# A change to a kernel

A Trainium2 kernel in raw Bass. Each change is traced through the code before it is run; then its result is given, and at the end why.

## The inputs

From the reference program:

~~~python
D_MODEL = 1024
BATCH = 1
SEQ = 256
DEPTH = 2
MEM_LEN = 256
HEAD_DIM = 128
A_HEADS = 8
B_HEADS = 8
A_WIDTH = A_HEADS * HEAD_DIM
B_WIDTH = B_HEADS * HEAD_DIM
EVEN_WIDTH = A_WIDTH + B_WIDTH
EVEN_IN = 3 * A_WIDTH + 3 * B_WIDTH + EVEN_WIDTH
C_WIDTH = D_MODEL
C_BLOCKS = 8
C_BLOCK_DIM = C_WIDTH // C_BLOCKS
CONV_WIDTH = 4
RG_C = 8.0
D_HEADS = 8
D_WIDTH = D_HEADS * HEAD_DIM
ODD_WIDTH = C_WIDTH + D_WIDTH
ODD_IN = C_WIDTH + 3 * D_WIDTH + ODD_WIDTH
HGRN_CHUNK = 32
RET_CHUNK = 64
MOBA_BLOCK = 256
MOBA_TOPK = 3
MOBA_QCHUNK = 16
ROPE_THETA = 500000.0
ROPE_DIM = HEAD_DIM // 4
RET_THETA = 10000.0
XA_HEADS = 4
XA_HEAD_DIM = 128
XA_WIDTH = XA_HEADS * XA_HEAD_DIM
N_EVEN = (DEPTH + 1) // 2
N_ODD = DEPTH // 2
EPS = 1e-6
kernel_name = 'hybrid_hgrn2_moba_rglru_retention'
~~~

The reference program's inputs, by name, type and shape:

~~~text
x: float32 [1, 256, 1024]
mem: float32 [1, 256, 1024]
positions: int32 [1, 256]
hgrn_lb_logits: float32 [3, 1024]
ev_norm: float32 [1, 1024]
ev_w_in: float32 [1, 1024, 8192]
ev_hgrn_gain: float32 [1, 1024]
ev_w_out: float32 [1, 2048, 1024]
od_norm: float32 [1, 1024]
od_w_in: float32 [1, 1024, 6144]
od_conv_w: float32 [1, 4, 1024]
od_conv_b: float32 [1, 1024]
od_rg_wa: float32 [1, 8, 128, 128]
od_rg_ba: float32 [1, 1024]
od_rg_wx: float32 [1, 8, 128, 128]
od_rg_bx: float32 [1, 1024]
od_rg_lambda: float32 [1, 1024]
od_ret_gain: float32 [1, 1024]
od_ret_bias: float32 [1, 1024]
od_w_out: float32 [1, 2048, 1024]
xa_norm: float32 [2, 1024]
xa_mem_norm: float32 [2, 1024]
xa_wq: float32 [2, 1024, 512]
xa_wkv: float32 [2, 1024, 1024]
xa_wo: float32 [2, 512, 1024]
final_norm: float32 [1024]
~~~

## The kernel

This version passes the check below. Parts that the changes do not touch are left out, as marked.

~~~python
from contextlib import ExitStack
import numpy as np
import concourse.bass as bass
from concourse import mybir
F32 = mybir.dt.float32
F32R = mybir.dt.float32r
I32 = mybir.dt.int32
ALU = mybir.AluOpType
ACT = mybir.ActivationFunctionType
AX_X = mybir.AxisListType.X
P = 128
S = 256
D = 1024
KC = D // P
T = S // P
HG = 4
EPS = 1e-6
# ... lines 18 to 36 left out
SLABS = []
# ... lines 38 to 45 left out
for _g in range(2):
    SLABS += [("D", "q", "F", _g), ("D", "k", "F", _g), ("D", "v", "T", _g), ("D", "z", "F", _g)]
SLABS += [("OUT1", (0, 0), "T", 0), ("OUT1", (0, 1), "T", 0), ("OUT1", (1, 0), "T", 0), ("OUT1", (1, 1), "T", 0)]
SLABS += [("XA1", "v", "T", 0), ("XA1", "q", "F", 0), ("XA1", "o", "W", 0)]
NSLAB = len(SLABS)
# ... lines 51 to 54 left out
for _n, (_stage, _part, _kind, _g) in enumerate(SLABS):
    if _stage[:3] == "OUT" and _part[0] == 1:
        TURN[_n] = TURN[_n - 2]
    else:
        TURN[_n] = _t
        _t += 2 if _kind == "W" or (_stage[:2] == "XA" and _part == "q") else 1
ROW_SLABS = [n for n, (_stage, _part, _kind, _g) in enumerate(SLABS)
             if _kind == "T" and not (_stage[:3] == "OUT" and _part[0] == 0)]
def hybrid_trunk(nc, I, out):
    with ExitStack() as ctx:
        def sb(name, shape, dt=F32):
            return ctx.enter_context(nc.sbuf_tensor(name, shape, dt))
        def sem(name):
            return ctx.enter_context(nc.semaphore(name))
# ... lines 69 to 73 left out
        y_hi = sb("y_hi", [P, 2 * KC, S], F32R)
        y_lo = sb("y_lo", [P, 2 * KC, S], F32R)
        x_sb = sb("x_residual", [P, T, D])
        memT = sb("memT", [P, KC, S])
        W = sb("work", [P, 6, 1024])
# ... lines 79 to 81 left out
        junk = sb("junk", [P, 1024])
# ... lines 83 to 101 left out
        st = sb("stats", [P, 64])
        def wview(i, n=1):
            return W[:, i:i + n, :].rearrange("p a b -> p (a b)")
# ... lines 105 to 108 left out
        rope_tmp = junk[:, :].rearrange("p (h t) -> p h t", h=4)
        fgain = wview(1)
        kx = scan_mask[:, :].rearrange("p (h t) -> p h t", h=4)
        proj = [ctx.enter_context(nc.psum_tensor(f"proj{i}", [P, 512], F32)) for i in range(4)]
        head = [ctx.enter_context(nc.psum_tensor(f"head{i}", [P, 512], F32)) for i in range(4)]
# ... lines 114 to 127 left out
        fgain_landed = sem("fgain_landed")
        out_landed = sem("out_landed")
# ... lines 130 to 154 left out
        x_added = sem("x_added")
        last_filled = sem("last_filled")
# ... lines 157 to 188 left out
        xf_ready = sem("xf_ready")
        gates_psum = sem("gates_psum")
        rgate_ready = sem("rgate_ready")
        igate_ready = sem("igate_ready")
        decay_ready = sem("decay_ready")
        one_minus = sem("one_minus")
        root_ready = sem("root_ready")
        root_used = sem("root_used")
# ... lines 197 to 210 stand in the diff
            return W[:, i, :].rearrange("p (h r c) -> p h r c", h=4, r=4)
        def param(name, k):
            c = PARAM_AT[name] + k
            return prm[:, c:c + 1]
        def dram_slab(n):
            stage, part, kind, g = SLABS[n]
            if stage in ("A", "B"):
                col = {"A": "qfi", "B": "qkv"}[stage].find(part) * D + 3 * D * (stage == "B")
                if part == "z":
                    col = 6 * D + D * (stage == "B")
                return I["ev_w_in"][0][:, col + 512 * g:col + 512 * g + 512].rearrange("(k p) n -> p k n", p=P)
            if stage in ("C", "D"):
                col = {"x": 0, "q": D, "k": 2 * D, "v": 3 * D, "z": 4 * D + D * (stage == "D")}[part]
                return I["od_w_in"][0][:, col + 512 * g:col + 512 * g + 512].rearrange("(k p) n -> p k n", p=P)
            if stage in ("OUT0", "OUT1"):
                w = I["ev_w_out" if stage == "OUT0" else "od_w_out"][0]
                kh, c = part
                return w[D * kh:D * kh + D, 512 * c:512 * c + 512].rearrange("(k p) n -> p k n", p=P)
# ... lines 229 to 235 left out
        def raw_quarter(n, q):
# ... lines 237 to 242 left out
            pair, half = (q // 2, q % 2) if n == NSLAB - 1 else (q % 2, q // 2)
            return r.rearrange("p (k c) -> p k c", k=4)[:, 2 * pair:2 * pair + 2, 512 * half:512 * half + 512]
        def ring_quarter(ring, n, q):
            return ring[:, q, :].rearrange("p (k c) -> p k c", k=KC if SLABS[n][2] == "F" else 2)
        def bank(n, u, half=0):
            return proj[2 * ((TURN[n] + half) % 2) + u]
        def free_of(n, u, half=0):
            return bank_free[2 * ((TURN[n] + half) % 2) + u]
        def filled(eng, n, u, half=0):
# ... lines 252 to 255 left out
            eng.wait_ge(quarter_used, 4 * n + (2 * u + 2 if kind == "F" else 2 * half + 2 if kind == "W" else 4))
# ... lines 257 to 260 left out
        def turned_at(k):
            return head[k % 4][:, S * (k // 4):S * (k // 4) + S]
# ... lines 263 to 268 left out
        def _(sp):
            for t in range(T):
                sp.dma_start(x_sb[:, t, :], I["x"][0][P * t:P * t + P, :]).then_inc(x_landed[t], 16)
            def first_quarter(q):
                sp.dma_start(raw_quarter(0, q), dram_slab(0)[:, :, P * q:P * q + P]).then_inc(first_landed[q], 16)
            for q in range(4):
                first_quarter(q)
            for n in range(1, NSLAB):
                if n == 2:
                    sp.dma_start(const[:], I["shape_constants"]).then_inc(pos_landed, 16)
                    sp.dma_start(memT[:, 0, :].bitcast(I32), I["positions"].broadcast_to([P, S])).then_inc(pos_landed, 16)
                if n >= 2:
                    sp.wait_ge(lo_ready, 4 * (n - 1))
                if n == slab("B", "z", 0):
                    sp.dma_start(mem_rows, I["mem"][0].rearrange("(t p) d -> p t d", p=P)).then_inc(mem_landed, 16)
                if n == slab("C", "x", 0):
                    for m, name in enumerate(("od_rg_wa", "od_rg_wx")):
                        for g in range(2):
                            sp.dma_start(rg_w[:, 2 * g + m], I[name][0][4 * g:4 * g + 4].rearrange(
                                "h i j -> i h j")).then_inc(rg_landed[g], 16)
                sp.dma_start(raw[:, n % 2, :].rearrange("p (k c) -> p k c", k=4 if SLABS[n][2] == "W" else KC),
                             dram_slab(n)).then_inc(w_landed[n % 2], 16)
            sp.wait_ge(turned, 4 * 5)
            sp.dma_start(fgain, I["final_norm"].rearrange("(a d) -> a d", a=1).broadcast_to([P, D])
                         ).then_inc(fgain_landed, 16)
# ... lines 294 to 302 stand in the diff
            pool.memset(ident[:], 0.0)
            pool.drain()
            pool.affine_select(out=ident[:], in_=ident[:], compare_op=ALU.not_equal, fill=1.0, base=0,
                               pattern=[[-1, P]], channel_multiplier=1)
            pool.memset(avg[:], 1.0 / P)
            pool.drain().then_inc(masks_ready, 1)
            for name, rows in PARAM_ROWS[1:]:
                src = I[name]
                src = (src.rearrange("(k p) -> k p", p=P) if len(src.shape) == 1 else
                       src.rearrange("a (k p) -> (a k) p", p=P) if len(src.shape) == 2 else
                       src.rearrange("a b (k p) -> (a b k) p", p=P))
                r = PARAM_AT[name]
                t = r // P
                pool.dma_start(prm_rows[r - P * t:r - P * t + rows, t, :], src).then_inc(prm_landed, 16)
# ... lines 317 to 338 left out
            def y_low(i):
                G = i % 4
                pool.wait_ge(y_hi_ready, i + 1 + 2 * (i >= 4))
                pool.tensor_tensor(y_lo[:, 4 * G:4 * G + 4, :], y_src(i), y_hi[:, 4 * G:4 * G + 4, :].bitcast(F32),
# ... lines 343 to 364 left out
                pool.tensor_tensor(xf, blocks(5), blocks(5), ALU.mult).then_inc(a_squared, 1)
            keys_carried(0)
            y_low(0)
            keys_carried(1)
            for i in range(1, 4):
                y_low(i)
            rg_products(0)
            y_low(4)
# ... lines 373 to 388 stand in the diff
                n, q = divmod(4 * n + q + 3, 4)
                if n >= NSLAB:
                    return
                if n == 0:
                    act.wait_ge(first_landed[q], 16)
                elif q == 0:
                    act.wait_ge(w_landed[n % 2], 16 * ((n + 1) // 2))
                if n >= 1:
                    act.wait_ge(quarter_used, 4 * (n - 1) + q + 1)
                act.activation(ring_quarter(w_hi, n, q), raw_quarter(n, q), ACT.Copy).then_inc(hi_ready, 1)
            def square_half(i, src, c):
                if i > 1 and c == 0:
                    act.wait_ge(inv_ready, i - 1)
                for t in range(T):
                    act.drain()
                    last = act.activation(junk[:, 0:512], src[:, t, 512 * c:512 * c + 512], ACT.Square,
                                          accum_out=st[:, 2 * c + t:2 * c + t + 1])
                last.then_inc(sumsq, 1)
            def root(i):
                act.wait_ge(inv_ready, i)
                act.activation(st[:, 6:8], st[:, 4:6], ACT.Sqrt).then_inc(rstd_ready, 1)
            def xT_high(i, j0, gain, gk):
                for k in range(KC):
# ... lines 412 to 415 left out
                    act.activation(xT_hi[:, k, :], turned_at(k), ACT.Copy,
                                   scale=param(gain, gk + k)).then_inc(xT_hi_ready, 1)
            def mn_high(layer):
                for k in range(KC):
                    act.activation(y_hi[:, k, :], memT[:, k, :], ACT.Copy,
                                   scale=param("xa_mem_norm", KC * layer + k)).then_inc(mn_hi_ready, 1)
            def silu(n):
                i = {"A": 0, "B": 2, "C": 4, "D": 6}[SLABS[n][0]] + SLABS[n][3]
# ... lines 424 to 426 left out
                for u in range(2):
                    act.activation(zs[:, 2 * u:2 * u + 2, :], bank(n, u)[:].rearrange("p (h t) -> p h t", h=2),
# ... lines 429 to 431 left out
            def copy_bank(n, u, dst, s):
                filled(act, n, u)
                act.activation(dst, bank(n, u)[:], ACT.Copy).then_inc(s, 1)
# ... lines 435 to 438 left out
            def y_high(i):
                G = i % 4
                act.wait_ge(y_ready, i + 1)
                act.activation(y_hi[:, 4 * G:4 * G + 4, :], y_src(i), ACT.Copy).then_inc(y_hi_ready, 1)
            def row_factor(t):
                act.wait_ge(x_landed[t], 16)
                act.drain()
                act.activation(junk[:], x_sb[:, t, :], ACT.Square, accum_out=st[:, t:t + 1])
                act.drain()
                act.activation(st[:, 4 + t:5 + t], st[:, t:t + 1], ACT.Sqrt, scale=1.0 / D,
                               bias=st[:, 60:61]).then_inc(row_root, 1)
            act.dma_start(prm_rows[0:KC, 0, :], I["ev_norm"].rearrange("a (k p) -> (a k) p", p=P)
                          ).then_inc(gain_landed, 16)
            act.preload_act_table(ACT.Sqrt)
# ... lines 453 to 456 left out
            act.activation(prm[:, 0:KC], proj[2][:, 0:KC], ACT.Copy).then_inc(prm_ready, 1)
# ... lines 458 to 465 left out
            act.activation(prm[:, KC:], proj[2][:, KC:N_ROWS], ACT.Copy).then_inc(prm_ready, 1)
# ... lines 467 to 469 left out
            act.activation(soft[:, 2, :], soft[:, 1, :], ACT.Exp, scale=-1.0).then_inc(soft_exp, 1)
            def squares_a(g):
                for u in range(2):
                    act.wait_ge(o_psum, 2 * g + u + 1)
                    act.activation(W[:, 5, 512 * u:512 * u + 512], head[u][:], ACT.Square).then_inc(o_square, 1)
            def rstd_a(g):
                for u in range(2):
                    act.wait_ge(ms_psum, 2 * g + u + 1)
                    act.activation(W[:, 5, 512 * u:512 * u + 512], head[2 + u][:], ACT.Ln, bias=st[:, 60:61])
                act.drain()
                act.activation(wview(5), wview(5), ACT.Exp, scale=-0.5).then_inc(o_rstd, 1)
            def forget_gate(f, g, u):
                filled(act, f, u)
                act.activation(W[:, 0, 512 * u:512 * u + 512], bank(f, u)[:], ACT.Sigmoid).then_inc(f_sig, 1)
                act.drain().then_inc(free_of(f, u), 1)
            def stage_a(g):
# ... lines 486 to 504 left out
                act.activation(wview(0), wview(2), ACT.Exp, scale=-1.0).then_inc(exps_ready, 1)
# ... lines 506 to 522 left out
            def softmax_exp(i, h, moba):
                act.wait_ge(row_max, i)
                for t in range(T):
# ... lines 526 to 530 left out
                    src = pr if moba else head[h][:, 256 * t:256 * t + 256]
                    act.activation(pr, src, ACT.Exp, bias=st[:, 24 + c:25 + c], scale=SCALE,
                                   accum_out=st[:, 32 + c:33 + c]).then_inc(probs, 1)
            def turn_rows_packed(n, u, w, s):
# ... lines 535 to 537 left out
                for h in range(2):
                    a = 64 * u + 32 * h
                    act.activation(packed[a:a + 32, 2 * w, :], bank(n, u)[0:32, S * h:S * h + S], ACT.Copy)
                copy_bank(n, u, W[:, w, 512 * u:512 * u + 512], s)
            def stage_b(g):
# ... lines 543 to 574 left out
                if g:
                    for j in range(4):
                        act.wait_ge(turned, 4 + j + 1)
                        act.activation(memT[:, j:KC:4, :], head[j][:].rearrange("p (k t) -> p k t", k=2),
                                       ACT.Copy).then_inc(memT_ready, 1)
# ... lines 580 to 592 left out
            def cross_high(layer, u):
                act.wait_ge(o_psum, 8 + 2 * layer + (4 if layer else 0) + u + 1)
                act.activation(y_hi[:, KC + 2 * u:KC + 2 * u + 2, :], head[u][:].rearrange("p (h t) -> p h t", h=2),
                               ACT.Copy).then_inc(y_hi_ready, 1)
            def query(nq, h):
                act.wait_ge(quarter_used, 4 * nq + h + 1)
                act.activation(blocks(0)[:, h, :], bank(nq, h % 2, h // 2)[:, 0:S], ACT.Copy).then_inc(q_rows, 1)
# ... lines 600 to 659 left out
            def norm_high(i):
                act.preload_act_table(ACT.Sqrt)
                act.wait_ge(x_added, 4 * (i - 1))
                square_half(i, x_sb, 1)
                root(i)
            def out_stage(name, layer, i):
# ... lines 666 to 689 left out
                act.wait_ge(x_added, 4 * (i - 1) - 2)
# ... lines 691 to 693 left out
            def wo_stage(no, i):
                for q in range(4):
# ... lines 696 to 698 left out
                    if q == 3:
                        act.wait_ge(x_added, 4 * (i - 1) - 2)
# ... lines 701 to 720 left out
            def gate(g, m):
# ... lines 722 to 724 left out
                for h in range(4):
                    if h % 2 == 0:
                        act.wait_ge(gates_psum, 4 * g + 2 * m + h // 2 + 1)
                    last = act.activation(blocks(3 + m)[:, h, :], head[2 * m + h // 2][:, S * (h % 2):S * (h % 2) + S],
                                          ACT.Sigmoid, bias=param(name, 4 * g + h))
                last.then_inc(s, 1)
            def decays(g):
# ... lines 732 to 734 left out
                for h in range(4):
                    act.activation(blocks(5)[:, h, :], blocks(3)[:, h, :], ACT.Exp,
                                   scale=soft[:, 7, 4 * g + h:4 * g + h + 1])
            def tanhs(g):
                act.drain()
                for h in range(4):
                    last = act.activation(blocks(3)[:, h, :], blocks(3)[:, h, :], ACT.Tanh,
                                          scale=soft[:, 6, 4 * g + h:4 * g + h + 1])
                last.then_inc(decay_ready, 1)
            def root_c(g):
                act.wait_ge(one_minus, g + 1)
                act.activation(wview(3), wview(3), ACT.Sqrt).then_inc(root_ready, 1)
            def stage_c(g):
                cx, z = slab("C", "x", g), slab("C", "z", g)
                cxp = wview(0, 2)[:, 0:4 * (S + 3)].rearrange("p (h t) -> p h t", h=4)
                def rows(u):
# ... lines 751 to 753 left out
                    act.activation(cxp[:, 2 * u:2 * u + 2, 3:S + 3], bank(cx, u)[:].rearrange("p (h t) -> p h t", h=2),
                                   ACT.Copy).then_inc(cx_ready, 1)
# ... lines 756 to 779 left out
            def rstd_d(g):
                for u in range(2):
                    act.wait_ge(ms_psum, 4 + 2 * g + u + 1)
                    act.activation(W[:, 4, 512 * u:512 * u + 512], head[2 + u][:], ACT.Ln, bias=st[:, 60:61])
                act.drain()
                act.activation(wview(4), wview(4), ACT.Exp, scale=-0.5).then_inc(o_rstd, 1)
            def dm(g, h):
# ... lines 787 to 789 left out
                act.activation(dmask[:, h, :], dist[:], ACT.Exp, scale=const[:, C_LOG_G + i:C_LOG_G + i + 1],
                               bias=st[:, 61:62]).then_inc(dmask_ready, 1)
            def swap_halves(n, u):
                filled(act, n, u)
                for a, b in ((0, 64), (64, 0)):
                    last = act.activation(rope_tmp[a:a + 64, 2 * u:2 * u + 2, :],
                                          bank(n, u)[b:b + 64, :].rearrange("p (h t) -> p h t", h=2), ACT.Copy)
                last.then_inc(halves_swapped, 1)
            def stage_d(g):
                q, k, v, z = (slab("D", c, g) for c in "qkvz")
# ... lines 800 to 807 left out
                else:
                    silu(slab("D", "z", 0))
# ... lines 810 to 847 left out
                for u in range(2):
                    act.wait_ge(o_psum, 10 + 2 * g + u + 1)
                    act.activation(W[:, 5, 512 * u:512 * u + 512], head[u][:], ACT.Square).then_inc(o_square, 1)
                act.preload_act_table_set("natural_log_exp_and_others")
            stage_c(0)
            stage_c(1)
            stage_d(0)
            stage_d(1)
# ... lines 856 to 884 stand in the diff
                n, q = divmod(4 * n + q + 3, 4)
                if n >= NSLAB:
                    return
                dve.wait_ge(hi_ready, 4 * n + q + 1)
                dve.tensor_tensor(ring_quarter(w_lo, n, q), raw_quarter(n, q),
                                  ring_quarter(w_hi, n, q).bitcast(F32), ALU.subtract).then_inc(lo_ready, 1)
            def rstd(i, wait=True):
                dve.wait_ge(sumsq, 2 * (i + 1))
                dve.tensor_tensor(st[:, 4:6], st[:, 0:2], st[:, 2:4], ALU.add)
                dve.drain()
                dve.tensor_scalar(st[:, 4:6], st[:, 4:6], 1.0 / D, EPS, ALU.mult, ALU.add)
                dve.drain()
                dve.reciprocal(st[:, 4:6], st[:, 4:6]).then_inc(inv_ready, 1)
                if wait:
                    dve.wait_ge(rstd_ready, i + 1)
            def norm_rows(i, src, dst, factor=True):
                if factor:
# ... lines 902 to 904 left out
                for c in range(2):
                    for t in range(T):
                        last = dve.tensor_scalar(dst[:, t, 512 * c:512 * c + 512], src[:, t, 512 * c:512 * c + 512],
                                                 st[:, 6 + t:7 + t], None, ALU.mult)
# ... lines 909 to 915 left out
            def mn_low(layer, use, ks):
                for k in ks:
                    dve.wait_ge(mn_hi_ready, KC * use + k + 1)
                    dve.scalar_tensor_tensor(out=y_lo[:, k, :], in0=memT[:, k, :],
                                             scalar=param("xa_mem_norm", KC * layer + k),
                                             in1=y_hi[:, k, :].bitcast(F32),
                                             op0=ALU.mult, op1=ALU.subtract).then_inc(mn_lo_ready, 1)
            def add_turn(n, c, half=0):
                for t in range(T):
                    filled(dve, n, t, half)
                    dve.tensor_tensor(x_sb[:, t, 512 * c:512 * c + 512], bank(n, t, half)[:],
                                      x_sb[:, t, 512 * c:512 * c + 512], ALU.add).then_inc(x_added, 1)
                dve.drain().then_inc(free_of(n, 0, half), 1)
                dve.nop().then_inc(free_of(n, 1, half), 1)
            dve.memset(st[:, 60:61], EPS)
            dve.memset(st[:, 61:62], float(np.log(SCALE)))
# ... lines 932 to 939 left out
            for t in range(T):
                dve.wait_ge(row_root, t + 1)
                dve.reciprocal(st[:, 6 + t:7 + t], st[:, 4 + t:5 + t])
                dve.drain()
                for c in range(2):
                    dve.tensor_scalar(mem_rows[:, t, 512 * c:512 * c + 512], x_sb[:, t, 512 * c:512 * c + 512],
                                      st[:, 6 + t:7 + t], None, ALU.mult).then_inc(row_normed, 1)
# ... lines 947 to 969 left out
            dve.tensor_tensor(lbp[:, 3, :], lbp[:, 0, :], lbp[:, 1, :], ALU.add)
            dve.drain()
            dve.tensor_tensor(lbp[:, 3, :], lbp[:, 3, :], lbp[:, 2, :], ALU.add)
# ... lines 973 to 977 left out
            dve.tensor_scalar(lbp[:, 5, :], lbp[:, 4, :], -1.0, 1.0, ALU.mult, ALU.add)
            dve.drain()
            def angles():
# ... lines 981 to 991 left out
                dve.tensor_scalar(kk, sn, float(1 / (2 * np.pi)), ROUND, ALU.mult, ALU.add)
# ... lines 993 to 995 left out
                for c in (TWO_PI_A, TWO_PI_B, TWO_PI_C):
                    dve.scalar_tensor_tensor(out=sn, in0=kk, scalar=-c, in1=sn, op0=ALU.mult, op1=ALU.add)
                    dve.drain()
                dve.tensor_scalar(cs, sn, float(np.pi / 2), None, ALU.add)
# ... lines 1000 to 1002 left out
                dve.tensor_tensor(cs, cs, kk, ALU.add)
                dve.drain()
                dve.tensor_scalar(trig[:], trig[:], PI_IN, -PI_IN, ALU.min, ALU.max).then_inc(angles_ready, 1)
            def softplus():
                dve.wait_ge(soft_exp, 1)
                e, s, s2, p = (soft[:, j, :] for j in (2, 3, 4, 5))
                dve.tensor_scalar(s, e, 2.0, None, ALU.add)
# ... lines 1010 to 1018 left out
                for c in (13, 11, 9, 7, 5, 3):
                    dve.scalar_tensor_tensor(out=p, in0=p, scalar=1.0 / c, in1=s2, op0=ALU.add, op1=ALU.mult)
                    dve.drain()
                dve.scalar_tensor_tensor(out=p, in0=p, scalar=1.0, in1=s, op0=ALU.add, op1=ALU.mult)
                dve.tensor_scalar(soft[:, 0, :], soft[:, 0, :], 0.0, None, ALU.max)
                dve.drain()
                dve.scalar_tensor_tensor(out=p, in0=p, scalar=2.0, in1=soft[:, 0, :], op0=ALU.mult, op1=ALU.add)
# ... lines 1026 to 1032 left out
            def forget(g, u):
                dve.wait_ge(f_sig, 2 * g + u + 1)
                for h in (2 * u, 2 * u + 1):
                    dve.tensor_scalar(blocks(0)[:, h, :], blocks(0)[:, h, :], lbp[:, 5, 4 * g + h:4 * g + h + 1],
                                      lbp[:, 4, 4 * g + h:4 * g + h + 1], ALU.mult, ALU.add)
# ... lines 1038 to 1046 left out
            def stage_a(g):
# ... lines 1048 to 1058 left out
                dve.tensor_scalar(wview(1), wview(0), -1.0, 1.0, ALU.mult, ALU.add).then_inc(f_ready, 1)
# ... lines 1060 to 1104 left out
                for h in range(4):
                    dve.wait_ge(att_psum, 4 * g + h + 1)
                    dve.copy_predicated(att[:, h, :], seen[:], head[h][:, 0:3 * P]).then_inc(att_ready, 1)
                ahead(z, 2)
                ahead(z, 3)
            def rope_moba(w, ready, done, cnt, n, q):
# ... lines 1111 to 1122 left out
                last.then_inc(done, 1)
            def softmax_max(i, h, moba):
                dve.wait_ge(scores, i)
                if moba:
                    for t in range(T):
# ... lines 1128 to 1130 left out
                        dve.tensor_tensor_reduce(out=sc, in0=head[h][:, a:b], in1=causal[:, a:b], scale=1.0,
                                                 scalar=3 * NEG, op0=ALU.add, op1=ALU.max,
                                                 accum_out=st[:, 16 + c:17 + c])
# ... lines 1134 to 1286 left out
            norm_rows(3, x_sb, W[:, 0:2, :])
# ... lines 1288 to 1290 left out
            def conv(g, u):
# ... lines 1292 to 1295 left out
                for h in (2 * u, 2 * u + 1):
                    dve.tensor_scalar(xf[:, h, :], cxp[:, h, 0:S], param("od_conv_w", 4 * g + h),
                                      param("od_conv_b", 4 * g + h), ALU.mult, ALU.add)
                for j in range(1, 4):
                    dve.drain()
                    for h in (2 * u, 2 * u + 1):
                        last = dve.scalar_tensor_tensor(out=xf[:, h, :], in0=cxp[:, h, j:j + S],
                                                        scalar=param("od_conv_w", KC * j + 4 * g + h),
                                                        in1=xf[:, h, :], op0=ALU.mult, op1=ALU.add)
                last.then_inc(xf_ready, 1)
            def one_minus_a2(g):
                dve.wait_ge(a_squared, g + 1)
                dve.scalar_tensor_tensor(out=blocks(3), in0=conv_out(g), scalar=1.0, in1=blocks(3), op0=ALU.add,
                                         op1=ALU.mult).then_inc(one_minus, 1)
                dve.memset(blocks(5)[:, :, 0:1], 0.0)
            def gated_c(g):
# ... lines 1312 to 1315 left out
                dve.tensor_tensor_scan(row, wview(5), wview(4), 0.0, ALU.mult, ALU.add).then_inc(h_ready, 1)
# ... lines 1317 to 1338 left out
            def rope_full(n, u, w, done, i):
                dve.wait_ge(halves_swapped, i)
                src = bank(n, u)[:].rearrange("p (h t) -> p h t", h=2)
                dst = blocks(w)[:, 2 * u:2 * u + 2, :]
                tmp = rope_tmp[:, 2 * u:2 * u + 2, :]
                dve.tensor_tensor(dst, src, trig[:, 0:1, :].broadcast_to([P, 2, S]), ALU.mult)
                dve.tensor_tensor(tmp, tmp, trig[:, 1:2, :].broadcast_to([P, 2, S]), ALU.mult)
                dve.drain().then_inc(free_of(n, u), 1)
                dve.tensor_tensor(dst, dst, tmp, ALU.add).then_inc(done, 1)
            def gated_d(g):
# ... lines 1349 to 1351 left out
                for h in range(4):
                    dve.scalar_tensor_tensor(out=blocks(2)[:, h, :], in0=head[h // 2][:, S * (h % 2):S * (h % 2) + S],
# ... lines 1354 to 1357 left out
                for h in range(4):
                    last = dve.scalar_tensor_tensor(out=blocks(2)[:, h, :], in0=blocks(2)[:, h, :],
                                                    scalar=param("od_ret_bias", 4 * g + h), in1=zs[:, h, :],
                                                    op0=ALU.add, op1=ALU.mult)
                last.then_inc(y_ready, 1)
            def decayed(g, hs):
                for h in hs:
# ... lines 1365 to 1367 left out
                    dve.tensor_tensor(att[:, h, :], head[h][:, 0:384], dmask[:, h, :], ALU.mult).then_inc(att_ready, 1)
            def centred_rows(n, t):
                filled(dve, n, t)
                src = bank(n, t)[:].rearrange("p (h d) -> p h d", h=4)
                dve.tensor_reduce(v_sum[:, t, :, 0], src, AX_X, ALU.add)
                dve.drain()
                dve.scalar_tensor_tensor(out=v_sb[:, t, :].rearrange("p (h d) -> p h d", h=4),
                                         in0=v_sum[:, t, :, :].broadcast_to([P, 4, P]), scalar=-1.0 / P, in1=src,
                                         op0=ALU.mult, op1=ALU.add).then_inc(v_ready, 1)
                dve.drain().then_inc(free_of(n, t), 1)
            def stage_d(g):
                q, k, v, z = (slab("D", c, g) for c in "qkvz")
# ... lines 1380 to 1397 left out
                ahead(v, 2)
                ahead(v, 3)
                centred_rows(v, 0)
                centred_rows(v, 1)
                ahead(z, 0)
                decayed(g, (0, 1, 2, 3))
                if g == 0:
                    gated_c(1)
# ... lines 1406 to 1428 stand in the diff
            stage_c(1)
            stage_d(0)
# ... lines 1431 to 1450 stand in the diff
                pe.wait_ge(hi_ready, 4 * n + q + 1)
                pe.wait_ge(lo_ready, 4 * n + q + 1)
            def take_bank(n, u, half=0):
                before = (TURN[n] + half) // 2
                if before >= 1:
                    pe.wait_ge(free_of(n, u, half), before)
            def quarter_f(n, q, x_hi=xT_hi, x_lo=xT_lo, norm=None, four_banks=False, ks=range(KC)):
                if four_banks:
                    u, half, col = q % 2, q // 2, 0
                    if ks[0] == 0:
                        take_bank(n, u, half)
                else:
                    u, half, col = q // 2, 0, S * (q % 2)
# ... lines 1464 to 1466 left out
                dst = bank(n, u, half)[:, col:col + S]
                wh, wl = ring_quarter(w_hi, n, q), ring_quarter(w_lo, n, q)
                for k in ks:
                    if norm is not None:
                        pe.wait_ge(xT_lo_ready, KC * norm + k + 1)
                    pe.matmul(dst, wh[:, k, :], x_hi[:, k, :], start=(k == 0), stop=False)
                    pe.matmul(dst, wh[:, k, :], x_lo[:, k, :], start=False, stop=False)
                    last = pe.matmul(dst, wl[:, k, :], x_hi[:, k, :], start=False, stop=(k == KC - 1))
                if ks[-1] == KC - 1:
                    last.then_inc(quarter_used, 1)
            def quarter_t(n, q, x_hi, x_lo, k0, half=0, start=True, stop=True):
                first = start and (q % 2 == 0 if SLABS[n][2] == "W" else q == 0)
                final = stop and (q % 2 == 1 if SLABS[n][2] == "W" else q == 3)
                if first:
                    for t in range(T):
                        take_bank(n, t, half)
                split_ready(n, q)
                wh, wl = ring_quarter(w_hi, n, q), ring_quarter(w_lo, n, q)
                for t in range(T):
                    dst = bank(n, t, half)[:]
                    tok = slice(P * t, P * t + P)
                    for k in range(2):
                        pe.matmul(dst, x_hi[:, k0 + k, tok], wh[:, k, :], start=first and k == 0, stop=False)
                        pe.matmul(dst, x_lo[:, k0 + k, tok], wh[:, k, :], start=False, stop=False)
                        last = pe.matmul(dst, x_hi[:, k0 + k, tok], wl[:, k, :], start=False, stop=final and k == 1)
                    if t == 0 and final and SLABS[n][2] == "T":
                        last.then_inc(first_tile_filled, 1)
                last.then_inc(quarter_used, 1)
            def last_products(q, t):
                n, pair, half = NSLAB - 1, q // 2, q % 2
                if pair == 0:
# ... lines 1498 to 1512 stand in the diff
            def slab_t(n, qs=range(4), x=(xT_hi, xT_lo), k0=0, start=True, stop=True):
                for q in qs:
                    quarter_t(n, q, x[0], x[1], k0 + 2 * q, start=start, stop=stop)
            def turn_rows(src, norm):
                pe.wait_ge(normed, 2 * norm)
                for b in range(4):
                    for k in (b, b + 4):
                        for t in range(T):
                            last = pe.transpose(turned_at(k)[:, P * t:P * t + P], src[:, t, P * k:P * k + P], ident[:])
# ... lines 1522 to 1537 left out
            def first_quarter_products(n):
                take_bank(n, 0)
                pe.wait_ge(hi_ready, 1)
                dst = bank(n, 0)[:, 0:S]
                wh, wl = ring_quarter(w_hi, n, 0), ring_quarter(w_lo, n, 0)
                for k in range(KC):
                    pe.wait_ge(xT_lo_ready, k + 1)
                    pe.matmul(dst, wh[:, k, :], xT_hi[:, k, :], start=(k == 0), stop=False)
                    pe.matmul(dst, wh[:, k, :], xT_lo[:, k, :], start=False, stop=False)
                pe.wait_ge(first_lo, 1)
                for k in range(KC):
                    last = pe.matmul(dst, wl[:, k, :], xT_hi[:, k, :], start=False, stop=(k == KC - 1))
# ... lines 1550 to 1566 left out
            def mean_square_a(g):
                for u in range(2):
                    pe.wait_ge(o_square, 2 * g + u + 1)
                    pe.matmul(head[2 + u][:], avg[:], W[:, 5, 512 * u:512 * u + 512], start=True, stop=True
                              ).then_inc(ms_psum, 1)
            def stage_a(g):
# ... lines 1573 to 1588 left out
                for h in range(4):
                    for t in range(T):
                        c = S * h + P * t
                        pe.matmul(head[h][:, S * t:S * t + P], W[:, 0, c:c + P], W[:, 4, c:c + P],
# ... lines 1593 to 1596 left out
                for h in range(4):
                    for t in range(T):
                        pe.matmul(head[h][0:64, S * t + 64:S * t + P], pairs(1)[:, h, 2 * t, :],
                                  pairs(1)[:, h, 2 * t + 1, :], start=True, stop=True)
                for h in range(4):
                    c = S * h
                    pe.matmul(head[h][:, P:S], W[:, 2, c:c + P], W[:, 2, c + P:c + S], start=True, stop=True
# ... lines 1604 to 1608 left out
            def values_out(h, spans):
                dst = head[h // 2][:, S * (h % 2):S * (h % 2) + S]
                for j, (t, a, w, src) in enumerate(spans):
                    last = pe.matmul(dst[:, a:a + w], v_sb[:, t, P * h:P * h + P], src, start=(j == 0),
                                     stop=(j == len(spans) - 1), skip_group_check=True)
                return last
            def turn_probs_b(g):
                for h in range(4):
                    pe.wait_ge(probs_norm, 4 * g + h + 1)
                    for c in range(3):
                        last = pe.transpose(head[h][:, P * c:P * c + P],
# ... lines 1620 to 1629 left out
            def stage_b(g):
# ... lines 1631 to 1654 left out
                for h in range(4):
                    pe.matmul(head[h][:, 0:P], W[:, 0, S * h:S * h + P], W[:, 1, S * h:S * h + P],
                              start=True, stop=True)
                    pe.matmul(head[h][:, P:3 * P], W[:, 0, S * h + P:S * h + S], W[:, 1, S * h:S * h + S],
                              start=True, stop=True).then_inc(scores, 1)
                slab_f(z, [1, 2, 3])
            def out_proj(name, layer):
                n = slab(name, (0, 0))
                done = 4 if layer == 0 else 10
                pe.wait_ge(y_lo_ready, done - 2)
                slab_t(n, [0], x=(y_hi, y_lo), stop=False)
# ... lines 1666 to 1675 left out
                pe.wait_ge(y_lo_ready, done)
# ... lines 1677 to 1857 left out
~~~

## The check

Each version is built for the chip and then run in the instruction-level simulator with its race detector on. The run must end, and the outputs must be finite and agree with the reference within bounds. A version can fail by a data race, a semaphore race, a deadlock, NaN or inf, wrong values, a read of memory that it has not written, or a refusal by the build. The simulator fills memory that was never written with NaN and refuses most reads of bytes that still belong to an earlier tile.

## Change 1, to the kernel above

~~~diff
--- before.py
+++ after.py
@@ -197,14 +197,13 @@
         h_ready = sem("h_ready")
         dmask_ready = sem("dmask_ready")
         halves_swapped = sem("halves_swapped")
-        first_half_ms = sem("first_half_ms")
+        early_ms = sem("early_ms")
         last_sumsq = sem("last_sumsq")
         last_root = sem("last_root")
         last_rstd = sem("last_rstd")
         fin_ready = sem("fin_ready")
         fin_act = sem("fin_act")
-        fin_pool = sem("fin_pool")
-        first_tile_gained = sem("first_tile_gained")
+        first_gained = sem("first_gained")
         def blocks(i):
             return W[:, i, :].rearrange("p (h t) -> p h t", h=4)
         def pairs(i):
@@ -294,9 +293,9 @@
             sp.wait_ge(fin_ready, 1)
             sp.dma_start(out[0][0:P, 512:1024], x_sb[:, 0, 512:1024]).then_inc(out_landed, 16)
             sp.wait_ge(fin_ready, 2)
-            sp.dma_start(out[0][P:S, 0:512], x_sb[:, 1, 0:512]).then_inc(out_landed, 16)
-            sp.wait_ge(fin_pool, 1)
             sp.dma_start(out[0][0:P, 0:512], x_sb[:, 0, 0:512]).then_inc(out_landed, 16)
+            sp.wait_ge(fin_ready, 3)
+            sp.dma_start(out[0][P:S, 512:1024], x_sb[:, 1, 512:1024]).then_inc(out_landed, 16)
             sp.wait_ge(out_landed, 16 * 4)
         @block.gpsimd
         def _(pool):
@@ -373,16 +372,14 @@
             rg_products(1)
             for i in range(5, 8):
                 y_low(i)
-            def first_tile_gain(c):
-                pool.wait_ge(x_added, 12 + c + 1)
-                pool.tensor_tensor(W[:, 2, 512 * c:512 * c + 512], x_sb[:, 0, 512 * c:512 * c + 512],
-                                   fgain[:, 512 * c:512 * c + 512], ALU.mult).then_inc(first_tile_gained, 1)
+            def last_gain(t, c):
+                pool.wait_ge(x_added, 12 + 2 * t + c + 1)
+                pool.tensor_tensor(W[:, 2 + t, 512 * c:512 * c + 512], x_sb[:, t, 512 * c:512 * c + 512],
+                                   fgain[:, 512 * c:512 * c + 512], ALU.mult).then_inc(first_gained, 1)
             pool.wait_ge(fgain_landed, 16)
-            first_tile_gain(0)
-            first_tile_gain(1)
-            pool.wait_ge(last_rstd, 1)
-            pool.drain()
-            pool.tensor_scalar(x_sb[:, 0, 0:512], W[:, 2, 0:512], st[:, 8:9], None, ALU.mult).then_inc(fin_pool, 1)
+            last_gain(0, 0)
+            last_gain(0, 1)
+            last_gain(1, 0)
         @block.scalar
         def _(act):
             def ahead(n, q):
@@ -856,29 +853,28 @@
             out_stage("OUT1", 1, 4)
             last_cross()
             act.preload_act_table(ACT.Sqrt)
-            def last_square(t, c):
-                act.wait_ge(x_added, 12 + 2 * t + c + 1)
+            def last_square(i, t, c0, width, acc):
+                act.wait_ge(x_added, 12 + i)
                 act.drain()
-                act.activation(junk[:, 0:512], x_sb[:, t, 512 * c:512 * c + 512], ACT.Square,
-                               accum_out=st[:, 2 * c + t:2 * c + t + 1]).then_inc(last_sumsq, 1)
+                act.activation(junk[:, 0:width], x_sb[:, t, c0:c0 + width], ACT.Square, scale=D ** -0.5,
+                               accum_out=st[:, acc:acc + 1]).then_inc(last_sumsq, 1)
             def root_of_tile(t):
-                act.wait_ge(first_half_ms, t + 1)
+                act.wait_ge(early_ms, t + 1)
                 act.drain()
-                act.activation(st[:, 6 + t:7 + t], st[:, 2 + t:3 + t], ACT.Sqrt, scale=1.0 / D,
+                act.activation(st[:, 6 + t:7 + t], st[:, 2 + t:3 + t], ACT.Sqrt,
                                bias=st[:, 4 + t:5 + t]).then_inc(last_root, 1)
-            def scaled(t, c):
-                act.wait_ge(last_rstd, t + 1)
-                act.activation(x_sb[:, t, 512 * c:512 * c + 512], W[:, 2 + t, 512 * c:512 * c + 512], ACT.Copy,
-                               scale=st[:, 8 + t:9 + t]).then_inc(fin_act, 1)
-            last_square(0, 0)
-            last_square(0, 1)
+            last_square(1, 0, 0, 512, 0)
+            last_square(2, 0, 512, 512, 2)
             root_of_tile(0)
-            last_square(1, 0)
-            last_square(1, 1)
+            last_square(3, 1, 0, 512, 1)
+            last_square(4, 1, 512, 256, 10)
+            last_square(5, 1, 768, 256, 3)
             root_of_tile(1)
-            scaled(1, 1)
+            act.wait_ge(first_gained, 3)
+            act.wait_ge(last_rstd, 2)
+            act.activation(x_sb[:, 1, 0:512], W[:, 3, 0:512], ACT.Copy, scale=st[:, 9:10]).then_inc(fin_act, 1)
             act.wait_ge(fin_act, 1)
-            act.dma_start(out[0][P:S, 512:1024], x_sb[:, 1, 512:1024]).then_inc(out_landed, 16)
+            act.dma_start(out[0][P:S, 0:512], x_sb[:, 1, 0:512]).then_inc(out_landed, 16)
         @block.vector
         def _(dve):
             def ahead(n, q):
@@ -1406,23 +1402,14 @@
                 ahead(z, 1)
                 ahead(z, 2)
                 ahead(z, 3)
-            def add_last(t, c):
-                dve.wait_ge(last_filled, 2 * t + c + 1)
-                dve.tensor_tensor(x_sb[:, t, 512 * c:512 * c + 512], bank(NSLAB - 1, t, c)[:],
-                                  x_sb[:, t, 512 * c:512 * c + 512], ALU.add).then_inc(x_added, 1)
-            def last_gain(c):
-                dve.drain()
-                dve.tensor_tensor(W[:, 3, 512 * c:512 * c + 512], x_sb[:, 1, 512 * c:512 * c + 512],
-                                  fgain[:, 512 * c:512 * c + 512], ALU.mult)
-            def mean_of_first_half(t):
-                dve.wait_ge(last_sumsq, 2 * t + 1)
-                dve.tensor_scalar(st[:, 4 + t:5 + t], st[:, t:t + 1], 1.0 / D, EPS, ALU.mult, ALU.add
-                                  ).then_inc(first_half_ms, 1)
+            def add_last(i, t, c0, src):
+                w = src.shape[-1]
+                dve.wait_ge(last_filled, i)
+                dve.tensor_tensor(x_sb[:, t, c0:c0 + w], src, x_sb[:, t, c0:c0 + w], ALU.add).then_inc(x_added, 1)
             def factor(t):
                 dve.wait_ge(last_root, t + 1)
                 dve.reciprocal(st[:, 8 + t:9 + t], st[:, 6 + t:7 + t]).then_inc(last_rstd, 1)
             def scaled(t, c):
-                dve.drain()
                 dve.tensor_scalar(x_sb[:, t, 512 * c:512 * c + 512], W[:, 2 + t, 512 * c:512 * c + 512],
                                   st[:, 8 + t:9 + t], None, ALU.mult).then_inc(fin_ready, 1)
             stage_c(0)
@@ -1431,20 +1418,25 @@
             stage_d(1)
             out_stage("OUT1", 1, 2)
             last_cross()
-            add_last(0, 0)
-            mean_of_first_half(0)
-            add_last(0, 1)
-            add_last(1, 0)
+            last = NSLAB - 1
+            add_last(1, 0, 0, bank(last, 0, 0)[:])
+            dve.wait_ge(last_sumsq, 1)
+            dve.tensor_scalar(st[:, 4:5], st[:, 0:1], EPS, None, ALU.add).then_inc(early_ms, 1)
+            add_last(2, 0, 512, bank(last, 0, 1)[:])
+            add_last(3, 1, 0, bank(last, 1, 0)[:])
+            factor(0)
+            add_last(4, 1, 512, bank(last, 1, 1)[:, 0:256])
+            add_last(5, 1, 768, head[2][:, 0:256])
+            dve.wait_ge(first_gained, 2)
             dve.wait_ge(fgain_landed, 16)
-            last_gain(0)
-            factor(0)
-            add_last(1, 1)
-            mean_of_first_half(1)
-            last_gain(1)
-            dve.wait_ge(first_tile_gained, 2)
             scaled(0, 1)
+            dve.wait_ge(last_sumsq, 4)
+            dve.tensor_scalar(st[:, 5:6], st[:, 1:2], st[:, 10:11], EPS, ALU.add, ALU.add).then_inc(early_ms, 1)
+            scaled(0, 0)
             factor(1)
-            scaled(1, 0)
+            dve.drain()
+            dve.scalar_tensor_tensor(out=x_sb[:, 1, 512:1024], in0=x_sb[:, 1, 512:1024], scalar=st[:, 9:10],
+                                     in1=fgain[:, 512:1024], op0=ALU.mult, op1=ALU.mult).then_inc(fin_ready, 1)
         @block.tensor
         def _(pe):
             def split_ready(n, q):
@@ -1498,15 +1490,20 @@
                     take_bank(n, t, half)
                 split_ready(n, q)
                 wh, wl = ring_quarter(w_hi, n, q), ring_quarter(w_lo, n, q)
-                dst = bank(n, t, half)[:]
                 tok = slice(P * t, P * t + P)
-                for k in range(2):
-                    kc = KC + 2 * pair + k
-                    pe.matmul(dst, y_hi[:, kc, tok], wh[:, k, :], start=(pair == 0 and k == 0), stop=False)
-                    pe.matmul(dst, y_lo[:, kc, tok], wh[:, k, :], start=False, stop=False)
-                    last = pe.matmul(dst, y_hi[:, kc, tok], wl[:, k, :], start=False, stop=(pair == 1 and k == 1))
-                if pair:
-                    last.then_inc(last_filled, 1)
+                def columns(dst, cols):
+                    for k in range(2):
+                        kc = KC + 2 * pair + k
+                        pe.matmul(dst, y_hi[:, kc, tok], wh[:, k, cols], start=(pair == 0 and k == 0), stop=False)
+                        pe.matmul(dst, y_lo[:, kc, tok], wh[:, k, cols], start=False, stop=False)
+                        done = pe.matmul(dst, y_hi[:, kc, tok], wl[:, k, cols], start=False, stop=(pair == 1 and k == 1))
+                    if pair:
+                        done.then_inc(last_filled, 1)
+                if t and half:
+                    columns(bank(n, t, half)[:, 0:256], slice(0, 256))
+                    columns(head[2][:, 0:256], slice(256, 512))
+                else:
+                    columns(bank(n, t, half)[:], slice(0, 512))
             def slab_f(n, qs=range(4), x=(xT_hi, xT_lo), norm=None):
                 for q in qs:
                     quarter_f(n, q, x[0], x[1], norm=norm if q == 0 else None)
~~~

### Trace

1. Hunks in order.
   - Semaphores: `first_half_ms` becomes `early_ms`, `first_tile_gained` becomes `first_gained`, and `fin_pool` goes.
   - SP: three output DMAs wait on `fin_ready` 1, 2, 3.
   - Pool: `last_gain` writes W[:,2,0:512], W[:,2,512:1024], W[:,3,0:512]. The drain and the Pool scaling go.
   - ACT: five squares into st columns 0, 2, 1, 10, 3 with scale `D ** -0.5`, two roots, one scaling, one DMA.
   - DVE: five `add_last`, `early_ms` written twice, `factor`, and `scaled` without its `dve.drain()`. A final `scalar_tensor_tensor` is added.
   - PE: tile 1, half 1 splits into bank(n,1,1)[:,0:256] and head[2][:,0:256].

2. Output coverage. `fin_ready` 1 is `scaled(0, 1)` and SP sends tile 0, columns 512:1024. Value 2 is `scaled(0, 0)` and SP sends columns 0:512. Value 3 is the final DVE instruction and SP sends tile 1, columns 512:1024. ACT sends tile 1, columns 0:512 after `fin_act` 1. Four DMAs of 16 meet `out_landed` 64. The quarters are each sent once.

3. Counts on `last_filled`. Pair 1 gives one increment for each of (0,0), (0,1), (1,0), and two for (1,1), so five if the left-out call order follows the old indices 2t+c+1. `add_last` waits 1 to 5 and adds 512, 512, 512, 256, 256 columns. Weight slices 0:256 and 256:512 go with x columns 512:768 and 768:1024. The match is exact.

4. PSUM flags. For (1,1), pair 0, k=0 gives start=True on the proj bank and again on head[2]. These are different banks, so neither start clears the other's bits (the Trainium skill's PSUM page: a first matmul clears its own 2 KiB bank). DVE reads the proj half while PE writes head[2], also another bank. Does head[2] still have a reader from `last_cross` when pair 0 writes it? The cross-attention order and its waits are in left-out lines, so this stays open; the printed lines show no fault.

5. Arithmetic. The square of x/32 summed over a row is sum/1024. Tile 0: st[4] = st[0] + EPS, and the root takes st[2] + st[4]. Tile 1: st[5] = st[1] + st[10] + EPS, and the root takes st[3] + st[5]. Removing `scale=1.0 / D` from the root agrees with the prescaled squares. The scalar operands are fp32 [P,1] columns in SBUF. Each value is written before it is read; prior users of column 10 are not printed.

6. Progress. DVE add 1 gives `x_added` 13, ACT square 1 gives `last_sumsq` 1, and DVE writes `early_ms` 1. DVE adds 2 and 3 (14, 15) before `factor(0)`; ACT square 2 needs 14 and root 0 needs `early_ms` 1, so `last_root` 1 arrives. Adds 4 and 5 make 16 and 17. Pool needs 13, 14, 15 and gives `first_gained` 3. DVE waits for `last_sumsq` 4, which needs 16. Root 1 needs `early_ms` 2 and square 5, then `factor(1)` passes. No cycle appears, and each semaphore here has one incrementing engine.

7. Overwrites of x_sb. `scaled(0, 1)` writes tile 0's second half. ACT's square of it precedes root 0 behind a drain, and `factor(0)` waits for that root. Pool's read is closed by `first_gained` 2. The first half closes the same way. The final DVE write of tile 1's second half follows `last_root` 2, after square 5. ACT's write of tile 1's first half follows its own drained square 3 and `first_gained` 3. All closed.

8. ACT's other accesses. Each square has `act.drain()` before it, which covers junk. Root 1 drains before reading st[3]. The scaling reads st[9] after `last_rstd` 2 and W[:,3] after `first_gained` 3. The Pool products read fgain after `fgain_landed`, and so does the final DVE product. These close.

9. DVE's own read after write. `factor(0)` issues `dve.reciprocal(st[:, 8:9], ...)` with `last_rstd` 1. Next come add 4, add 5, `dve.wait_ge(first_gained, 2)`, `dve.wait_ge(fgain_landed, 16)`, then `scaled(0, 1)` reading st[:, 8:9] as its pointer scalar. The drain was in the old `scaled` and is removed. Does any wait stand in for it? `last_rstd` 1 is awaited by nobody; ACT waits only for 2. `first_gained` 2 depends on `x_added` 14, from add 2, before the reciprocal. `last_filled` 4 and 5 come from PE, and the printed PE products never wait for the reciprocal. So no semaphore path leads from the reciprocal to this read.

10. Weight of that gap. The Trainium skill's VectorE page states that a same-engine read-after-write through a [P,1] scalar is not made safe by program order, and that a semaphore or one intervening DVE op removes the stale read as measured. Two adds intervene, so silicon would probably be right. The check is a race detector over explicit ordering. The kernel drains elsewhere in the same situation: old Pool code drained between `first_tile_gain(0)` and its reader although another product and a wait lay between.

11. Later reads. `scaled(0, 0)` comes after `last_sumsq` 4, which depends on `x_added` 16 from add 4, issued after the reciprocal, so a path through ACT exists. `factor(1)` is followed by `dve.drain()`, which covers st[9] and the x_sb adds. Only `scaled(0, 1)` lacks both.

12. Forecast. Counts, arithmetic and output coverage hold. The one access with neither drain nor semaphore path is the st[:, 8:9] read in `scaled(0, 1)`, on every schedule. A detector that asks for explicit same-engine ordering should report it first; one that accepts intervening instructions would let it through. The reuse of head[2] is a lesser uncertainty. A data race is the likelier result.

Verdict before the run: it fails with a data race (chance of passing: 42 in 100).

### Result

The version failed with a data race.

~~~text
RaceCondition: Single-core race (core 0)
READ(stats) without proper synchronization with prior op WRITE(stats) which is DVE instruction #620, but this READ is only synchronized with DVE instructions through #618.
Prior Instruction I-2442 : DVE Reciprocal wait:S[last_root]>=1 out=[dt.float32@stats_set+8:[[64, 128], [1, 1]]] in=[dt.float32@stats_set+6:[[64, 128], [1, 1]]]  update:S[last_rstd]++1
Current Instruction I-2449 : DVE TensorScalarPtr wait:S[fgain_landed]>=16 out=[dt.float32@x_residual_set+512:[[2048, 128], [1, 512]]] in=[dt.float32@work_set+2560:[[6144, 128], [1, 512]], dt.float32@stats_set+8:[[64, 128], [1, 1]]] op0=AluOpType.mult reverse0=False op1=AluOpType.bypass reverse1=False apply_transpose=False is_tensor_scalar_addr=False is_scalar_tensor_tensor=False is_tensor_tensor_scan=False negate_second_output=False  update:S[fin_ready]++1
~~~

## Trying a fix

Step 9 found it: the Prior Instruction is the `factor(0)` reciprocal, DVE #620, writing stats+8; the Current one is `scaled(0, 1)`, ordered only through #618. The removed `dve.drain()` set it off. One drain before `scaled(0, 1)` also covers `scaled(0, 0)`; `factor(1)` already has one.

~~~diff
--- before.py
+++ after.py
@@ -1430,4 +1430,5 @@
             dve.wait_ge(first_gained, 2)
             dve.wait_ge(fgain_landed, 16)
+            dve.drain()
             scaled(0, 1)
             dve.wait_ge(last_sumsq, 4)
~~~

The drain completes the reciprocal and all five adds before `scaled(0, 1)` reads `st[:, 8:9]`, and it changes no count and can wait on no other engine. The later reads are ordered by semaphores or by the final drain. What remains is a fault hidden behind the first: likely candidates are an earlier user of `head[2]` or of stats column 10 in left-out lines. Passing is much the likelier result. Chance of passing: 87 in 100.

The patched version passed the check.

The pass confirms that the drain before `scaled(0, 1)` cures the reported race and that no second fault was hidden behind it in the simulator; the patched version was not run on a chip. The drain also holds `scaled(0, 1)` for the fifth add, whose columns it does not touch. A drain between `factor(0)` and that add would also stand between write and read.

## Why change 1 failed

The deciding rule is the detector's, as its message words it: a read must be synchronized with the prior write, on the same engine too. Before the change, two drains stood between this write and this read: the one in `last_gain(1)` and the one in `scaled`. The change removed both.

The Trainium skill's VectorE page agrees that program order alone is not enough, but it measured that one intervening DVE op removes the stale read. Two adds intervene here, so a chip would likely read the right value; not run.

The trace in hindsight. Step 9 decided it: it followed `last_rstd`, `first_gained` and `last_filled` and found no path to the read in `scaled(0, 1)`.

Step 12 left open whether the detector accepts intervening instructions. The result settles that here: two adds did not satisfy it. Step 10's view of silicon is an inference from the page's measurement, not run.

Step 11 holds `scaled(0, 0)` safe through `last_sumsq` 4, which needs `x_added` 16 from the fourth add, after the reciprocal. The patched version has a drain before it anyway, so that path alone was not tested.

Steps 3, 4 and 5 rested on left-out lines for the call order, the reuse of `head[2]` and column 10. The patched version keeps all three and passes, which settles them for the simulator only.

To carry over. When a helper loses its drain and instructions are reordered on DVE, look for a drain between each DVE write and a later DVE access to the same bytes. Where there is none, trace each remaining wait back to the exact DVE instruction it proves complete, and check that this is at or after that write, whether the bytes are a scalar column or a tensor. Intervening DVE instructions did not count as ordering for this detector.
